# A change to a kernel

A Trainium2 kernel in Tile for eight cores. Each change is traced through the code before it is run; then its result is given, and at the end why.

## The inputs

From the reference program:

~~~python
D_MODEL = 1024
BATCH = 1
SEQ = 2048
DEPTH = 2
GRID_W = 64
CTX_LEN = 256
EPS = 1e-6
POOL_GROUPS = 4
POOL_WINDOWS = (2, 4, 8, 16)
POOL_WIDTH = D_MODEL // 4
POOL_GROUP_DIM = POOL_WIDTH // POOL_GROUPS
HEAD_DIM = 128
N_Q_HEADS = (D_MODEL - POOL_WIDTH) // HEAD_DIM
N_KV_HEADS = 2
ATT_WIDTH = N_Q_HEADS * HEAD_DIM
KV_WIDTH = N_KV_HEADS * HEAD_DIM
Q_BLOCK = 128
ROPE_THETA = 10000.0
ROPE_FREQS = HEAD_DIM // 4
EVEN_SPLITS = (POOL_WIDTH, 2 * POOL_WIDTH, 2 * POOL_WIDTH + ATT_WIDTH,
               2 * POOL_WIDTH + ATT_WIDTH + KV_WIDTH, 2 * POOL_WIDTH + ATT_WIDTH + 2 * KV_WIDTH)
EVEN_IN = 2 * POOL_WIDTH + 2 * ATT_WIDTH + 2 * KV_WIDTH
EVEN_MIX = POOL_WIDTH + ATT_WIDTH
HY_ORDER = 2
HY_WIDTH = 3 * D_MODEL // 4
HY_EMB = 33
HY_BANDS = (HY_EMB - 1) // 2
HY_HIDDEN = 64
HY_DECAY_TARGET = 1e-2
HY_FAST_DECAY = 0.3
HY_SLOW_DECAY = 1.5
FN_WIDTH = D_MODEL - HY_WIDTH
ODD_IN = (HY_ORDER + 2) * HY_WIDTH + 2 * FN_WIDTH
ODD_MIX = HY_WIDTH + FN_WIDTH
~~~

The reference program's inputs, by name, type and shape, before any split over the cores:

~~~text
x: bfloat16 [1, 2048, 1024]
c: bfloat16 [1, 1024]
ctx: bfloat16 [1, 256, 1024]
c_ctx: bfloat16 [1024]
w_mod: bfloat16 [2, 1024, 3072]
b_mod: bfloat16 [2, 3072]
norm_g: bfloat16 [2, 1024]
ev_w_in: bfloat16 [1, 1024, 2560]
ev_w_out: bfloat16 [1, 1024, 1024]
pool_w: bfloat16 [1, 4, 64, 64]
pool_scale: bfloat16 [1, 256]
q_norm_g: bfloat16 [1, 128]
k_norm_g: bfloat16 [1, 128]
od_w_in: bfloat16 [1, 1024, 3584]
od_w_out: bfloat16 [1, 1024, 1024]
hy_conv_w: bfloat16 [1, 3, 2304]
hy_conv_b: bfloat16 [1, 2304]
hy_w1: bfloat16 [1, 33, 64]
hy_b1: bfloat16 [1, 64]
hy_w2: bfloat16 [1, 64, 64]
hy_b2: bfloat16 [1, 64]
hy_w3: bfloat16 [1, 64, 3072]
hy_freq: bfloat16 [1, 64]
hy_skip: bfloat16 [1, 2, 768]
fn_w: bfloat16 [1, 256, 256]
final_g: bfloat16 [1024]
~~~

## The kernel

This version passes the check below. Parts that the changes do not touch are left out, as marked.

~~~python
import math
import numpy as np
import ml_dtypes
import concourse.bass as bass
import concourse.tile as tile
from concourse import mybir
BF = mybir.dt.bfloat16
FH = mybir.dt.float16
F32 = mybir.dt.float32
ALU = mybir.AluOpType
ACTF = mybir.ActivationFunctionType
AX = mybir.AxisListType
RG = [list(range(8))]
# ... lines 14 to 73 left out
def _fft_consts():
# ... lines 75 to 111 left out
    for r in range(16):
        f1 = r if r <= 8 else r - 8
        ph = 2 * np.pi * a16 * f1 / 16
# ... lines 115 to 119 left out
    for f1 in range(16):
        th = 2 * np.pi * ((b[:, None] * (f1 + 16 * f2[None, :])) % 2048) / 2048
# ... lines 122 to 126 left out
def _filter_consts():
    L = 2048
    t = np.linspace(0.0, 1.0, L, dtype=np.float32).astype(np.float64)[:, None]
    w = (2.0 * math.pi * np.arange(L) / L)[:, None]
    f = np.linspace(1e-4, 15, 16, dtype=np.float32).astype(np.float64)[None, :]
    emb = np.concatenate([t, np.cos(f * w), -np.sin(f * w)], -1)
    rev = (L - np.arange(L)) % L
    e2 = np.concatenate([emb.T, emb[rev].T], 0)
# ... lines 135 to 137 left out
    mx, mn = math.log(1e-2) / 0.3, math.log(1e-2) / 1.5
# ... lines 139 to 148 left out
def _fn_cs():
    k = np.arange(256)
    th = 2 * np.pi * (np.outer(k, k) % 256) / 256
    n = 1.0 / math.sqrt(2048.0 * 256.0)
    return np.stack([np.cos(th) * n, np.sin(th) * n], 1).reshape(256, 512)
def kernel(tc, ins, outs):
# ... lines 155 to 158 left out
    pid = nc.partition_id()
# ... lines 160 to 171 left out
    d_emb = inl("c_emb", embc)
    d_dec = inl("c_dec", dec)
    d_fcs = inl("c_fcs", _fn_cs())
    x, ctx = ins["x"], ins["ctx"]
# ... lines 176 to 178 left out
    with ExitStack() as st:
# ... lines 180 to 182 left out
        wk = st.enter_context(tc.sbuf_pool(name="work", bufs=2))
        dp = st.enter_context(tc.tile_pool(name="dram", bufs=1, space=bass.MemoryType.DRAM))
        pp = st.enter_context(tc.psum_pool(name="psum", bufs=1))
        def ps(shape, dt=F32, tag="s", name="ps"):
            bufs = {"s": 5, "t": 2, "o": 1}[tag]
            return pp.tile(shape, dt, tag=tag, name=name, bufs=bufs)
        def T(shape, dt=BF, name="t", tag=None, pool=None, **kw):
            return (pool or cp).tile(shape, dt, name=name, tag=tag or name, **kw)
        def RING(shape, name, dt=BF):
            return cp.tile(shape, dt, name=name, tag="ring", bufs=4)
        def BIG(shape, name, dt=BF):
            return cp.tile(shape, dt, name=name, tag="big6", bufs=4)
# ... lines 195 to 200 left out
        def dump(name, ap):
            if dbg is not None and name in dbg:
                shape = list(ap.shape)
                d = nc.dram_tensor("dbg_" + name, shape, ap.dtype)
                nc.sync.dma_start(out=d[tuple(slice(None) for _ in shape)], in_=ap)
        man = ExitStack()
        man.enter_context(tc.manual_schedule(engines={mybir.EngineType.PE, mybir.EngineType.Activation, mybir.EngineType.DVE, mybir.EngineType.Pool, mybir.EngineType.SP}))
        sync = nc.sync
        cc_raw = T([128, 2, 8], name="cc_raw")
        bm = T([1, 2, 384], name="bm")
        nc.scalar.dma_start(out=cc_raw[:, 0, :], in_=ins["c"][0, :].rearrange("(p k) -> p k", k=8))
        nc.scalar.dma_start(out=cc_raw[:, 1, :], in_=ins["c_ctx"][:].rearrange("(p k) -> p k", k=8))
# ... lines 213 to 218 stand in the diff
        sync.dma_start(out=cxt[:], in_=ctx[0, :, :])
        sm = T([128, 832], name="sm")
        sync.dma_start(out=sm[:], in_=d_sm[:, :])
        rows = T([95, 128], name="rows")
        sync.dma_start(out=rows[0:16, :], in_=ins["norm_g"][:, :].rearrange("l (k p) -> (l k) p", p=128))
        sync.dma_start(out=rows[90:91, :], in_=ins["q_norm_g"][:, :])
        sync.dma_start(out=rows[91:92, :], in_=ins["k_norm_g"][:, :])
# ... lines 226 to 249 stand in the diff
        def rpow(out_ap, ss_ap, inv_n, post=1.0):
            p, n = ss_ap.shape
            tmp = wk.tile([128, 16], F32, name="rpt")
            nc.vector.tensor_scalar(tmp[:p, :n], ss_ap, inv_n, 1e-6, op0=ALU.mult, op1=ALU.add)
            if post == 1.0:
# ... lines 255 to 260 left out
        nc.scalar.activation(cth[:], cc_raw[:], ACTF.Tanh, scale=0.5)
        cth2 = wk.tile([128, 2, 8], F32, name="cth2")
        nc.vector.tensor_scalar(cth2[:], cth[:], 0.5, 0.5, op0=ALU.mult, op1=ALU.add)
        cc = T([128, 8, 2], name="cc")
        nc.vector.tensor_tensor(cc[:].rearrange("p k s -> p s k"), cth2[:], cc_raw[:], op=ALU.mult)
        modp = T([128, 2, 2, 8, 2], F32, name="modp")
        gateb = T([128, 2, 1024], FH, name="gateb")
        m_alls = [None, None]
        def modulate_mm(l):
            m_loc = T([2, 384], FH, name="m_loc%d" % l)
            pm = ps([2, 384], tag="o")
            for k in range(8):
                nc.tensor.matmul(pm[:], cc[:, k, :], wm[:, l, k, :], start=(k == 0), stop=False)
            nc.tensor.matmul(pm[:], ones_b[0:1, 0:2], bm[0:1, l, :], start=False, stop=True)
            nc.vector.tensor_copy(m_loc[:], pm[:])
            return m_loc
        def modulate_x(l, m_loc):
            m_all = T([2, 8, 384], FH, name="m_all%d" % l, tag=("bigB", "hkT")[l])
            m_alls[l] = m_all
            with tc.collective(replica_groups=RG, shared_outs=[m_all[:]], sems=1) as c_:
                inc = c_.remote_dma_broadcast_einops(m_all[:], m_loc[:], remote_sem=c_.sems[0], repeat="R p f -> S p R f")
                c_.wait_inc(c_.sems[0], inc, acquire=[m_all[:]])
        def mrow(l, t):
            n0 = t * 128
            return m_alls[l][0:2, n0 // 384, n0 % 384:n0 % 384 + 128]
        def modparams(l):
            pm = ps([128, 16, 2], tag="o")
            for t in range(16):
                nc.tensor.matmul(pm[:, t, :], mrow(l, t), IDH[0:2, 0:2], start=True, stop=True)
            nc.vector.tensor_copy(modp[:, l, 0, :, :], pm[:, 0:8, :])
            sc1 = wk.tile([128, 8, 2], F32, name="sc1")
            nc.vector.tensor_scalar(sc1[:], pm[:, 8:16, :], 1.0, None, op0=ALU.add)
            nc.vector.tensor_tensor(modp[:, l, 1, :, :], sc1[:], prm[:, l * 8:(l + 1) * 8].unsqueeze(2).to_broadcast([128, 8, 2]), op=ALU.mult)
        def gates(l):
            for hh in range(2):
                pm = ps([128, 512], tag="t")
                for t in range(4):
# ... lines 298 to 305 stand in the diff
        nc.scalar.activation(sq_junk[0:32, :], cxt[:], ACTF.Square, accum_out=ss[0:32, 2:3])
        rs = T([128, 4], F32, name="rs")
        rpow(rs[:, 0:3], ss[:, 0:3], 1.0 / 1024)
        modulate_x(0, m_loc0)
        nc.gpsimd.memset(Wkv[0:1, 0, 256:257], 0.0)
        sync.dma_start(out=Wkv[:, :, 256:512], in_=w0v[:, :, 1536:1792])
# ... lines 312 to 319 stand in the diff
        nc.vector.tensor_copy(IDH[:], ID)
        IDF = T([128, 128], F32, name="IDF")
        nc.vector.tensor_copy(IDF[:], ID)
        prm = T([128, 95], F32, name="prm")
        pp_ = ps([128, 95], BF, tag="o")
        nc.tensor.transpose(pp_[:], rows[:], ID[0:95, 0:95])
        nc.vector.tensor_copy(prm[:], pp_[:])
        xn = T([128, 2, 1024], FH, name="xn", tag="yT")
        for q in range(2):
# ... lines 329 to 334 stand in the diff
            pt = ps([128, 2, 288], FH)
            pts.append(pt)
            for kk in range(2):
                k = k2 * 2 + kk
                for q in range(2):
                    nc.tensor.transpose(pt[:, kk, q * 128:(q + 1) * 128], xn[:, q, k * 128:(k + 1) * 128], IDH[:])
                nc.tensor.transpose(pt[:, kk, 256:288], cxn[:, k * 128:(k + 1) * 128], IDH[0:32, 0:32])
        modparams(0)
        for k2 in range(4):
            for kk in range(2):
                k = k2 * 2 + kk
                for (c0, c1, s_) in ((0, 256, 0), (256, 288, 1)):
                    if kk == 0:
                        nc.scalar.activation(hT[:, k, c0:c1], pts[k2][:, kk, c0:c1], ACTF.Identity, bias=modp[:, 0, 0, k, s_:s_ + 1], scale=modp[:, 0, 1, k, s_:s_ + 1])
                    else:
                        nc.vector.tensor_scalar(hT[:, k, c0:c1], pts[k2][:, kk, c0:c1], modp[:, 0, 1, k, s_:s_ + 1], modp[:, 0, 0, k, s_:s_ + 1], op0=ALU.mult, op1=ALU.add)
        dump("hT", hT[:])
        qg = prm[:, 90:92]
        Ct = T([128, 2, 288], F32, name="Ct", tag="Ct")
        rotg = T([128, 2, 128], FH, name="rotg")
# ... lines 355 to 357 left out
        KV = T([128, 1088], FH, name="KV", tag="KV")
# ... lines 359 to 363 left out
        for h in range(2):
# ... lines 365 to 368 left out
            kb = wk.tile([128, 288], FH, name="qb", tag="qb")
            nc.scalar.copy(kb[:], pk[:])
            sq = wk.tile([128, 288], BF, name="qsq", tag="qsq")
            nc.scalar.activation(sq[:], pk[:], ACTF.Square)
            kbs.append(kb)
            sqs.append(sq)
        def vproj(t, c0, n, out_ap, eng):
            m = 128 if t < 2 else 32
            pv = ps([128, 256], tag="t")
            for k in range(8):
                nc.tensor.matmul(pv[0:m, :], hT[:, k, t * 128:t * 128 + m], Wkv[:, k, c0:c0 + 256], start=(k == 0), stop=(k == 7))
# ... lines 380 to 384 left out
        for h in range(2):
            pr = ps([128, 288])
            nc.tensor.matmul(pr[:], rotg[:, 1, :], kbs[h][:], start=True, stop=True)
            for t in range(3):
                n = 128 if t < 2 else 32
                nc.tensor.matmul(kss[0:n, h * 3 + t:h * 3 + t + 1], sqs[h][:, t * 128:t * 128 + n], ones_b[:, 0:1], start=True, stop=True)
# ... lines 391 to 394 left out
            nc.gpsimd.tensor_tensor(kk_t[:, h, :], t1[:], t2[:], op=ALU.add)
# ... lines 396 to 400 left out
        cv = T([32, 256], FH, name="cv")
        vproj(2, 256, 256, cv[:], 0)
        ed_in = dp.tile([48, 256], FH, name="ed_in")
        ed_out = dp.tile([8, 48, 256], FH, name="ed_out")
        sync.dma_start(out=ed_in[0:32, :], in_=cv[:])
        av = T([128, 2, 256], FH, name="av")
# ... lines 407 to 418 left out
        KVa = T([128, 8, 1088], FH, name="KVa", tag="bigB")
        gates(0)
        edv = ed_out[:, :, :].rearrange("r a b -> (r a b)")
        with tc.collective(replica_groups=RG, shared_outs=[KVa[:], edv], sems=2) as c_:
            i1 = c_.remote_dma_broadcast_einops(KVa[:], KV[:], remote_sem=c_.sems[0], repeat="R p f -> S p R f")
            i2 = c_.remote_dma_broadcast_einops(edv, ed_in[:, :].rearrange("a b -> (a b)"), remote_sem=c_.sems[1], repeat="R c -> S (R c)")
            c_.wait_inc(c_.sems[0], i1, acquire=[KVa[:]])
            c_.wait_inc(c_.sems[1], i2, acquire=[edv])
        nc.gpsimd.memset(wm[0:1, 1, 0, 0:1], 0.0)
        sync.dma_start(out=wm[:, 1, :, :], in_=ins["w_mod"][1, :, :].rearrange("(p k) n -> p k n", k=8))
        qT = T([128, 6, 256], FH, name="qT", tag="qT")
        qss = ps([128, 16], tag="o")
        pend = None
        def q_rest(h, pk, kb, sq):
            pr = ps([128, 256])
            nc.tensor.matmul(pr[:], rotg[:, 0, :], kb[:, 0:256], start=True, stop=True)
            for t in range(2):
                nc.tensor.matmul(qss[:, h * 2 + t:h * 2 + t + 1], sq[:, t * 128:(t + 1) * 128], ones_b[:, 0:1], start=True, stop=True)
# ... lines 437 to 440 left out
            nc.vector.tensor_tensor(qT[:, h, :], t1[:, 0:256], t2[:, 0:256], op=ALU.add)
        for h in range(6):
# ... lines 443 to 445 left out
            kb = wk.tile([128, 288], FH, name="qb", tag="qb")
            nc.scalar.copy(kb[:, 0:256], pk[:])
            sq = wk.tile([128, 288], BF, name="qsq", tag="qsq")
            nc.scalar.activation(sq[:, 0:256], pk[:], ACTF.Square)
# ... lines 450 to 461 left out
        CV = T([128, 2, 256], FH, name="CV")
        for t in range(2):
            sync.dma_start(out=CV[:, t, :], in_=ed_out[t * 4:(t + 1) * 4, 0:32, :])
        halo = T([128, 256], FH, name="halo")
        sync.dma_start(out=halo[:], in_=ed_out[:, 32:48, :])
        pw = T([128, 2, 128], name="pw")
        nc.gpsimd.memset(pw[:], 0.0)
# ... lines 469 to 483 stand in the diff
        sync.dma_start(out=mskt[:], in_=d_msk[bass.ds(pid, 1), :, :].rearrange("o p f -> (o p) f"))
        def silu2(out_ap, in_ps, n, tag):
            th = wk.tile([128, 512], F32, name="sth", tag="sth")
            nc.scalar.activation(th[:, 0:n], in_ps, ACTF.Tanh, scale=0.5)
            nc.vector.scalar_tensor_tensor(out_ap, th[:, 0:n], 1.0, in_ps, op0=ALU.add, op1=ALU.mult)
# ... lines 489 to 498 left out
        yT = T([128, 8, 256], FH, name="yT", tag="yT")
        psc = T([128, 2], F32, name="psc")
        nc.vector.tensor_scalar(psc[:], prm[:, 88:90], 0.5, None, op0=ALU.mult)
        def u_bg(t, c0, c1):
            pv = ps([128, 512], tag="t")
            for k in range(8):
                nc.tensor.matmul(pv[:, 0:c1 - c0], hT[:, k, t * 128:(t + 1) * 128], Wb[:, k, c0:c1], start=(k == 0), stop=(k == 7))
            silu2(bg[:, t, c0:c1], pv[:, 0:c1 - c0], c1 - c0, "bg")
        def u_ag(g):
            pv = ps([128, 256], tag="t")
            for k in range(8):
                nc.tensor.matmul(pv[:], wap[:, k * 256 + g * 128:k * 256 + (g + 1) * 128], hT[:, k, 0:256], start=(k == 0), stop=(k == 7))
            silu2(ag[:, g, :], pv[:], 256, "ag")
        def u_pool(cg):
            pd = ps([128, 256], tag="t")
            for gi in range(2):
                g = cg * 2 + gi
                for t in range(3):
                    lh = av[:, t, g * 64:(g + 1) * 64] if t < 2 else halo[:, g * 64:(g + 1) * 64]
                    nc.tensor.matmul(pd[gi * 64:(gi + 1) * 64, :], lh, plb[:, g, t, :], start=(t == 0), stop=(t == 2))
            dT = wk.tile([128, 256], FH, name="dT", tag="qb")
            nc.scalar.copy(dT[:], pd[:])
# ... lines 521 to 570 stand in the diff
        sync.dma_start(out=wap[:, 2048:5120], in_=d_pool[bass.ds(pid, 1), :, :].rearrange("o p f -> (o p) f"))
        FB = T([128, 17, 3, 128], name="FB")
        sync.dma_start(out=FB[:].rearrange("p a b c -> p (a b c)"), in_=d_fb[:, :])
        wov = ins["ev_w_out"][0, :, :].rearrange("(k p) n -> p k n", p=128)
        wo0 = []
        for hh in range(2):
            w_ = RING([128, 8, 512], "wo0")
            sync.dma_start(out=w_[:], in_=wov[:, :, hh * 512:(hh + 1) * 512])
            wo0.append(w_)
        w1v = ins["od_w_in"][0, :, :].rearrange("(k p) n -> p k n", p=128)
        W1 = {}
        def ldw1(nm, c0, c1):
            W1[nm] = RING([128, 8, c1 - c0], "W1" + nm)
# ... lines 584 to 589 stand in the diff
                nc.tensor.matmul(sb[:, o:o + 256], qT[:, h, q * 128:(q + 1) * 128], kap, start=True, stop=True)
            return sb
        class Step:
            pass
        def att_max(s_, b):
            n = 512 if b < 4 else 256
            nc.vector.reduce_max(s_.mx5[:, b:b + 1], s_.S[b][:, 0:n], axis=AX.X)
        def att_bias(s_):
            mx = wk.tile([128, 2], F32, name="mx")
            hq = s_.h * 2 + s_.q
# ... lines 600 to 610 stand in the diff
            s_ = Step()
            s_.h, s_.q, s_.S = h, q, []
            s_.mx5 = wk.tile([128, 8], F32, name="mx5")
            return s_
        def att_T(s_, g3):
            if g3 == 0:
                s_.PT = BIG([128, 18, 128], "PT", FH)
            pt = ps([128, 6, 128], FH, tag="t")
            for i in range(6):
                kt = g3 * 6 + i
                nc.tensor.transpose(pt[:, i, :], s_.P[:, kt * 128:(kt + 1) * 128], IDH[:])
            return pt
        def att_pv(s_):
            po = ps([128, 128], tag="o")
            for kt in range(18):
                nc.tensor.matmul(po[:], s_.PT[:, kt, :], vtile(s_.h // 3, kt), start=(kt == 0), stop=(kt == 17))
            s_.po = po
        def att_norm(s_):
            li = wk.tile([128, 2], F32, name="li")
            nc.vector.reduce_sum(li[:, 0:1], s_.l5[:, 0:5], axis=AX.X)
            nc.vector.reciprocal(li[:, 1:2], li[:, 0:1])
# ... lines 632 to 644 stand in the diff
            att_max(cur, b)
# ... lines 646 to 652 stand in the diff
                    nxt.S.append(att_mm(nxt.h, nxt.q, b))
# ... lines 654 to 675 stand in the diff
            smax(4)
# ... lines 677 to 733 stand in the diff
        fcs = T([128, 2, 512], name="fcs", tag="cxt")
        nc.sync.dma_start(out=fcs[:], in_=d_fcs[:, :].rearrange("(k p) n -> p k n", p=128))
        fw = T([128, 2, 256], name="fw", tag="uF")
        nc.sync.dma_start(out=fw[:], in_=ins["fn_w"][0, :, :].rearrange("(k p) n -> p k n", p=128))
# ... lines 738 to 745 left out
        for q in range(2):
            sqj = wk.tile([128, 1024], BF, name="sqj", tag="sqj")
            nc.scalar.activation(sqj[:], x1[:, q, :], ACTF.Square, accum_out=ss1[:, q:q + 1])
        rs1 = T([128, 2], F32, name="rs1")
        rpow(rs1[:], ss1[:], 1.0 / 1024)
        xn1 = T([128, 2, 1024], FH, name="xn1", tag="yT")
        for q in range(2):
            nc.vector.tensor_scalar(xn1[:, q, :], x1[:, q, :], rs1[:, q:q + 1], None, op0=ALU.mult)
        Ee = T([8, 2, 1024], FH, name="Ee", tag="xt")
        with tc.collective(replica_groups=RG, shared_outs=[Ee[:]], sems=1) as c_:
            i1 = c_.remote_dma_broadcast_einops(Ee[:, 0, :], xn1[0:1, 0, :], remote_sem=c_.sems[0], repeat="R p d -> S (R p) d")
            i2 = c_.remote_dma_broadcast_einops(Ee[:, 1, :], xn1[127:128, 1, :], remote_sem=c_.sems[0], repeat="R p d -> S (R p) d")
            c_.wait_inc(c_.sems[0], i1 + i2, acquire=[Ee[:]])
        hT1 = T([128, 8, 258], FH, name="hT1", tag="hT")
        for k2 in range(4):
            pt = ps([128, 2, 256], FH, tag="t")
            for kk in range(2):
                k = k2 * 2 + kk
                for q in range(2):
                    nc.tensor.transpose(pt[:, kk, q * 128:(q + 1) * 128], xn1[:, q, k * 128:(k + 1) * 128], IDH[:])
            for kk in range(2):
                k = k2 * 2 + kk
                if kk == 0:
                    nc.scalar.activation(hT1[:, k, 1:257], pt[:, kk, :], ACTF.Identity, bias=modp[:, 1, 0, k, 0:1], scale=modp[:, 1, 1, k, 0:1])
                else:
                    nc.vector.tensor_scalar(hT1[:, k, 1:257], pt[:, kk, :], modp[:, 1, 1, k, 0:1], modp[:, 1, 0, k, 0:1], op0=ALU.mult, op1=ALU.add)
# ... lines 772 to 778 left out
        nc.vector.tensor_tensor(e2[:], e1[:], modp[:, 1, 0, :, 0:1].to_broadcast([128, 8, 2]), op=ALU.add)
        nc.vector.tensor_tensor(hT1[:, :, 0:258:257], e2[:], mskt[:].unsqueeze(1).to_broadcast([128, 8, 2]), op=ALU.mult)
# ... lines 781 to 785 left out
        gt = T([128, 8, 256], name="gt", tag="xt")
        Fd = dp.tile([64, 2048], BF, name="Fd")
        def a2a(src, nj, dst):
            dview = dst[:, :].rearrange("(j i) t -> j i t", i=16)
            with tc.collective(replica_groups=RG, shared_outs=[dview], sems=1) as c_:
                i1 = c_.remote_dma_broadcast_einops(dview, src, remote_sem=c_.sems[0], rearrange="R (S i) j t -> S j i (R t)", sizes={"S": 8, "i": 16, "R": 8})
                c_.wait_inc(c_.sems[0], i1, acquire=[dview])
        def conv_group(g):
            U = T([128, 6, 256], name="U%d" % g, tag=("qT", "bg", "qT")[g])
            for j in range(6):
                p_ = proj(("v", "x1", "x2")[g], j * 128, 0, 258)
                jj = g * 6 + j
                t1 = wk.tile([128, 256], F32, name="cv1", tag="qt1")
                nc.scalar.activation(t1[:], p_[:, 1:257], ACTF.Identity, bias=prm[:, 70 + jj:71 + jj], scale=prm[:, 34 + jj:35 + jj])
                t2 = wk.tile([128, 256], F32, name="cv2", tag="qt2")
                nc.vector.scalar_tensor_tensor(t2[:], p_[:, 0:256], prm[:, 16 + jj:17 + jj], t1[:], op0=ALU.mult, op1=ALU.add)
                nc.vector.scalar_tensor_tensor(U[:, j, :], p_[:, 2:258], prm[:, 52 + jj:53 + jj], t2[:], op0=ALU.mult, op1=ALU.add)
            D = dp.tile([96, 2048], BF, name="D%d" % g)
# ... lines 804 to 812 left out
        uF = T([128, 2, 256], name="uF", tag="uF")
        for j in range(2):
            p_ = proj("f", j * 128, 1, 257)
            evac(uF[:, j, :], p_[:, 0:256])
        PQ = T([128, 4, 256], name="PQ", tag="KV")
        for j in range(4):
            p_ = ps([128, 256])
            for k in range(2):
                nc.tensor.matmul(p_[:], FM[:, k, j * 128:(j + 1) * 128], uF[:, k, :], start=(k == 0), stop=(k == 1))
# ... lines 822 to 826 left out
        Kf = T([128, 17, 2, 192], name="Kf", tag="Kf")
        for o in range(2):
            hkT = T([128, 24, 128], name="hkT", tag="hkT")
            nc.gpsimd.dma_start(out=hkT[:], in_=hkd[o][:, :].rearrange("(q c) (a b) -> (c a) q b", c=4, b=128))
            Yk = BIG([128, 32, 96], "Yk")
            for g4 in range(6):
                py = ps([128, 4, 4, 32], tag="t")
                for i in range(4):
                    nc.tensor.matmul(py[:, i, :, :].rearrange("p c r -> p (c r)"), hkT[:, g4 * 4 + i, :], FA32, start=True, stop=True)
# ... lines 836 to 854 left out
        for hh in range(2):
            w_ = RING([128, 8, 512], "wo1")
            nc.sync.dma_start(out=w_[:], in_=ins["od_w_out"][0, :, :].rearrange("(k p) n -> p k n", p=128)[:, :, hh * 512:(hh + 1) * 512])
# ... lines 858 to 860 left out
        Rsrc = dp.tile([128, 2048], BF, name="Rsrc")
        Rdst = dp.tile([1024, 256], BF, name="Rdst")
        if True:
            YF = BIG([128, 16, 64], "YF")
# ... lines 865 to 869 left out
            OF = BIG([32, 128, 16], "OF")
# ... lines 871 to 888 left out
            for o in range(2):
                Y = BIG([128, 32, 96], "Y")
# ... lines 891 to 895 left out
                U = BIG([128, 96, 32], "Uu")
                for f2_ in range(9):
# ... lines 898 to 902 left out
                    zb = wk.tile([128, 2, 2, 96], BF, name="zb", tag="qb")
                    nc.scalar.copy(zb[:, 0:nf], pz[:, 0:nf])
                    Ko = Kf[:, fs[0]:fs[0] + nf, :, o * 96:(o + 1) * 96]
                    A = wk.tile([128, 2, 2, 96], BF, name="pA", tag="qsq")
                    nc.vector.tensor_tensor(A[:, 0:nf], zb[:, 0:nf], Ko, op=ALU.mult)
                    B = wk.tile([128, 2, 2, 96], BF, name="pB", tag="qt1")
                    nc.vector.tensor_tensor(B[:, 0:nf, 0, :], zb[:, 0:nf, 0, :], Ko[:, :, 1, :], op=ALU.mult)
                    nc.gpsimd.tensor_tensor(B[:, 0:nf, 1, :], zb[:, 0:nf, 1, :], Ko[:, :, 0, :], op=ALU.mult)
                    Pp = wk.tile([128, 2, 2, 96], BF, name="pP", tag="qt2")
                    nc.vector.tensor_tensor(Pp[:, 0:nf, 0, :], A[:, 0:nf, 0, :], A[:, 0:nf, 1, :], op=ALU.subtract)
                    nc.vector.tensor_tensor(Pp[:, 0:nf, 1, :], B[:, 0:nf, 0, :], B[:, 0:nf, 1, :], op=ALU.add)
# ... lines 914 to 926 left out
                UT = BIG([128, 24, 128], "UT")
                for g8 in range(3):
                    pt = ps([128, 8, 128], BF, tag="t")
                    for i in range(8):
                        q = g8 * 8 + i
                        nc.tensor.transpose(pt[:, i, :], U[:, q * 4:(q + 1) * 4, :].rearrange("p c r -> p (c r)"), ID)
                    evac(UT[:, g8 * 8:(g8 + 1) * 8, :], pt[:])
                Xg = Zx1 if o == 0 else Zx2
                zn = BIG([128, 12, 128], "zn%d" % o)
                for g3 in range(3):
                    pz = ps([128, 4, 128])
                    for hh in range(2):
                        nc.tensor.matmul(pz[hh * 64:(hh + 1) * 64, :, :].rearrange("p a b -> p (a b)"), WI, UT[:, g3 * 8 + hh:g3 * 8 + 8:2, :], start=True, stop=True)
# ... lines 940 to 944 left out
            with tc.collective(replica_groups=RG, shared_outs=[rv], sems=1) as c_:
                i1 = c_.remote_dma_broadcast_einops(rv, Rsrc[:, :].rearrange("(j i) t -> j i t", i=16), remote_sem=c_.sems[0], rearrange="R j i (S t) -> S (R i) j t", sizes={"S": 8, "R": 8})
                c_.wait_inc(c_.sems[0], i1, acquire=[rv])
            yr = BIG([128, 8, 256], "yr")
            nc.sync.dma_start(out=yr[:], in_=rv)
            yT1 = T([128, 8, 256], name="yT1", tag="yT")
# ... lines 951 to 957 stand in the diff
            nc.tensor.matmul(pf[:], ones_b[0:1, :], fgr[0:1, hh * 512:(hh + 1) * 512], start=True, stop=True)
            evac(fgb[:, hh * 512:(hh + 1) * 512], pf[:])
        ss2 = T([128, 2], F32, name="ss2")
        rs2 = T([128, 2], F32, name="rs2")
        for q in range(2):
            x2 = BIG([128, 1024], "x2", F32)
            fin = BIG([128, 1024], "fin")
            for hh in range(2):
                pw_ = ps([128, 512])
                for k in range(8):
                    nc.tensor.matmul(pw_[:], yT1[:, k, q * 128:(q + 1) * 128], wo1[hh][:, k, :], start=(k == 0), stop=(k == 7))
                tg = wk.tile([128, 512], F32, name="tg", tag="tg")
                nc.vector.tensor_tensor(tg[:], pw_[:], gateb[:, 1, hh * 512:(hh + 1) * 512], op=ALU.mult)
                nc.vector.tensor_tensor(x2[:, hh * 512:(hh + 1) * 512], tg[:], x1[:, q, hh * 512:(hh + 1) * 512], op=ALU.add)
            sqj = wk.tile([128, 1024], BF, name="sqj", tag="sqj")
            nc.scalar.activation(sqj[:], x2[:], ACTF.Square, accum_out=ss2[:, q:q + 1])
            rpow(rs2[:, q:q + 1], ss2[:, q:q + 1], 1.0 / 1024)
            nc.vector.scalar_tensor_tensor(fin[:], x2[:], rs2[:, q:q + 1], fgb[:], op0=ALU.mult, op1=ALU.mult)
            fall = T([128, 8, 1024], name="fall", tag="bigB")
            with tc.collective(replica_groups=RG, shared_outs=[fall[:]], sems=1) as c_:
                i1 = c_.remote_dma_broadcast_einops(fall[:], fin[:], remote_sem=c_.sems[0], repeat="R p d -> S p R d")
                c_.wait_inc(c_.sems[0], i1, acquire=[fall[:]])
# ... lines 980 to 987 left out
~~~

## The check

Each version is built for the chip and then run in the instruction-level simulator with its race detector on. The run must end, and the outputs must be finite and agree with the reference within bounds. A version can fail by a data race, a semaphore race, a deadlock, NaN or inf, wrong values, a read of memory that it has not written, or a refusal by the build. The simulator fills memory that was never written with NaN and refuses most reads of bytes that still belong to an earlier tile. Tile gives a tile its slot at its first write; tiles of one tag take their slots in the order in which the code first writes them, while other ready work may be reordered; a deadlock over slots is found when the kernel is built.

## Change 1, to the kernel above

~~~diff
--- before.py
+++ after.py
@@ -213,6 +213,13 @@
         wm = RING([128, 2, 8, 384], "wm")
         sync.dma_start(out=wm[:, 0, :, :], in_=ins["w_mod"][0, :, :].rearrange("(p k) n -> p k n", k=8))
         sync.dma_start(out=bm[:], in_=ins["b_mod"][:, :].unsqueeze(0))
+        emb = wk.tile([33, 2, 2, 256], BF, name="emb", tag="sqj")
+        sync.dma_start(out=emb[:].rearrange("p a b c -> p (a b c)"), in_=d_emb[bass.ds(pid, 1), :, :].rearrange("o p f -> (o p) f"))
+        w1s = T([33, 64], name="w1s")
+        w2s = T([128, 64], name="w2s")
+        sync.dma_start(out=w1s[:], in_=ins["hy_w1"][0, :, :])
+        for i in range(2):
+            sync.dma_start(out=w2s[64 * i:64 * (i + 1), :], in_=ins["hy_w2"][0, :, :])
         xt = T([128, 2, 1024], name="xt", tag="xt")
         sync.dma_start(out=xt[:], in_=x[0, :, :].rearrange("(q p) d -> p q d", p=128))
         cxt = T([32, 1024], name="cxt", tag="cxt")
@@ -226,24 +233,16 @@
         for a, nm in enumerate(("hy_freq", "hy_b1", "hy_b2")):
             for i in range(2):
                 nc.gpsimd.dma_start(out=rows[92 + a:93 + a, 64 * i:64 * (i + 1)], in_=ins[nm][0:1, :])
-        sync.dma_start(out=rows[16:70, :], in_=ins["hy_conv_w"][0, :, :].rearrange("t (j p) -> (t j) p", p=128))
-        sync.dma_start(out=rows[70:88, :], in_=ins["hy_conv_b"][0, :].rearrange("(j p) -> j p", p=128))
-        sync.dma_start(out=rows[88:90, :], in_=ins["pool_scale"][0, :].rearrange("(j p) -> j p", p=128))
         FA16, FA32, WI, FG, ID, rot = sm[:, 0:256], sm[:, 256:384], sm[:, 384:448], sm[:, 448:576], sm[:, 576:704], sm[:, 704:832]
         w0v = ins["ev_w_in"][0, :, :].rearrange("(k p) n -> p k n", p=128)
         Wkv = RING([128, 8, 768], "Wkv")
         sync.dma_start(out=Wkv[:, :, 0:256], in_=w0v[:, :, 1280:1536])
-        emb = wk.tile([33, 2, 2, 256], BF, name="emb", tag="sqj")
-        sync.dma_start(out=emb[:].rearrange("p a b c -> p (a b c)"), in_=d_emb[bass.ds(pid, 1), :, :].rearrange("o p f -> (o p) f"))
-        w1s = T([33, 64], name="w1s")
-        w2s = T([128, 64], name="w2s")
-        sync.dma_start(out=w1s[:], in_=ins["hy_w1"][0, :, :])
-        for i in range(2):
-            sync.dma_start(out=w2s[64 * i:64 * (i + 1), :], in_=ins["hy_w2"][0, :, :])
         ones_b = T([128, 128], name="ones_b")
         nc.vector.memset(ones_b[:], 1.0)
         nhalf = T([128, 16], F32, name="nhalf")
         nc.vector.memset(nhalf[:], -0.5)
+        ss = T([128, 4], F32, name="ss")
+        nc.vector.memset(ss[:, 2:3], 1.0)
         selg = T([2, 128], FH, name="selg")
         nc.vector.memset(selg[:], 0.0)
         nc.vector.memset(selg[0:1, :], 1.0)
@@ -298,8 +297,6 @@
                     nc.tensor.matmul(pm[:, t * 128:(t + 1) * 128], selg[:], mrow(l, 16 + hh * 4 + t), start=True, stop=True)
                 nc.scalar.copy(gateb[:, l, hh * 512:(hh + 1) * 512], pm[:])
         m_loc0 = modulate_mm(0)
-        ss = T([128, 4], F32, name="ss")
-        nc.vector.memset(ss[:, 2:3], 1.0)
         sq_junk = wk.tile([128, 1024], BF, name="sqj", tag="sqj")
         for q in range(2):
             nc.scalar.activation(sq_junk[:], xt[:, q, :], ACTF.Square, accum_out=ss[:, q:q + 1])
@@ -312,8 +309,22 @@
         sync.dma_start(out=Wkv[:, :, 512:768], in_=w0v[:, :, 0:256])
         cs = T([128, 2, 288], F32, name="cs", tag="cs")
         sync.dma_start(out=cs[:], in_=d_cs[bass.ds(pid, 1), :, :].rearrange("o p (a t) -> p (o a) t", a=2))
+        w3s = T([128, 2, 96], name="w3s")
+        sk0 = T([1, 2, 96], name="sk0")
+        for o in range(2):
+            for i in range(2):
+                c0 = (o * 2 + i) * 768
+                sync.dma_start(out=w3s[64 * i:64 * (i + 1), o, :].rearrange("p (j i) -> p j i", i=16),
+                               in_=ins["hy_w3"][0, :, c0:c0 + 768].rearrange("p (j s) -> p j s", s=128)[:, :, bass.ds(pid * 16, 16)])
+            sync.dma_start(out=sk0[:, o, :].rearrange("p (j i) -> p j i", i=16),
+                           in_=ins["hy_skip"][0, o:o + 1, :].rearrange("p (j s) -> p j s", s=128)[:, :, bass.ds(pid * 16, 16)])
+        sync.dma_start(out=rows[16:70, :], in_=ins["hy_conv_w"][0, :, :].rearrange("t (j p) -> (t j) p", p=128))
+        sync.dma_start(out=rows[70:88, :], in_=ins["hy_conv_b"][0, :].rearrange("(j p) -> j p", p=128))
+        sync.dma_start(out=rows[88:90, :], in_=ins["pool_scale"][0, :].rearrange("(j p) -> j p", p=128))
         Wq = RING([128, 8, 768], "Wq")
         sync.dma_start(out=Wq[:], in_=w0v[:, :, 512:1280])
+        decay = T([96, 2, 2048], name="decay", tag="x1")
+        sync.dma_start(out=decay[:].rearrange("p a b -> p (a b)"), in_=d_dec[bass.ds(pid, 1), :, :].rearrange("o p f -> (o p) f"))
         Wb = RING([128, 8, 768], "Wb")
         sync.dma_start(out=Wb[:], in_=w0v[:, :, 1792:2560])
         IDH = T([128, 128], FH, name="IDH")
@@ -329,6 +340,43 @@
             nc.vector.tensor_scalar(xn[:, q, :], xt[:, q, :], rs[:, q:q + 1], None, op0=ALU.mult)
         cxn = T([32, 1024], FH, name="cxn", tag="cxn")
         nc.vector.tensor_scalar(cxn[:], cxt[:], rs[0:32, 2:3], None, op0=ALU.mult)
+        def u_h2a():
+            fpf_ = fpf
+            nc.vector.tensor_scalar(fpf_[:, 0:1], prm[:, 92:93], 1.0 / (2 * math.pi), None, op0=ALU.mult)
+            nc.vector.tensor_scalar(fpf_[:, 1:3], prm[:, 93:95], fpf_[:, 0:1], None, op0=ALU.mult)
+            p1 = ps([128, 256], tag="t")
+            for i in range(2):
+                for hl in range(2):
+                    nc.tensor.matmul(p1[64 * i:64 * (i + 1), :], w1s[:], emb[:, i, hl, :], start=(hl == 0), stop=(hl == 1))
+            sin_layer(h1f[:], p1[:], 1)
+            nc.vector.tensor_copy(h1h[:], h1f[:])
+            nc.vector.tensor_tensor(h1l[:], h1f[:], h1h[:], op=ALU.subtract)
+        def u_h2b():
+            p2 = ps([128, 256], tag="t")
+            for i in range(2):
+                sl = slice(64 * i, 64 * (i + 1))
+                nc.tensor.matmul(p2[sl, :], w2s[sl, :], h1h[sl, :], start=True, stop=False)
+                nc.tensor.matmul(p2[sl, :], w2s[sl, :], h1l[sl, :], start=False, stop=True)
+            sin_layer(h2l[:], p2[:], 2)
+        fpf = T([128, 4], F32, name="fpf")
+        MAGIC = 12582912.0
+        def sin_layer(out_t, pmm, bcol):
+            u = wk.tile([128, 256], F32, name="fu", tag="sth")
+            nc.vector.tensor_scalar(u[:], pmm, fpf[:, 0:1], fpf[:, bcol:bcol + 1], op0=ALU.mult, op1=ALU.add)
+            r = wk.tile([128, 256], F32, name="fr", tag="tg")
+            nc.vector.tensor_scalar(r[:], u[:], MAGIC, None, op0=ALU.add)
+            nc.vector.scalar_tensor_tensor(u[:], r[:], MAGIC, u[:], op0=ALU.subtract, op1=ALU.subtract)
+            nc.scalar.activation(out_t, u[:], ACTF.Sin, scale=-6.2831850)
+        h1f = wk.tile([128, 256], F32, name="h1f", tag="tg")
+        h1h = T([128, 256], name="h1h")
+        h1l = T([128, 256], name="h1l", tag="cv")
+        h2l = T([128, 256], name="h2l", tag="uF")
+        u_h2a()
+        u_h2b()
+        h2a = T([128, 8, 256], name="h2a", tag="Kf")
+        with tc.collective(replica_groups=RG, shared_outs=[h2a[:]], sems=1) as c_:
+            inc = c_.remote_dma_broadcast_einops(h2a[:], h2l[:], remote_sem=c_.sems[0], repeat="R p f -> S p R f")
+            c_.wait_inc(c_.sems[0], inc, acquire=[h2a[:]])
         hT = T([128, 8, 288], FH, name="hT", tag="hT")
         pts = []
         for k2 in range(4):
@@ -469,15 +517,6 @@
         for g in range(4):
             o = (g % 2) * 64
             sync.dma_start(out=pw[o:o + 64, g // 2, o:o + 64], in_=ins["pool_w"][0, g, :, :])
-        w3s = T([128, 2, 96], name="w3s")
-        sk0 = T([1, 2, 96], name="sk0")
-        for o in range(2):
-            for i in range(2):
-                c0 = (o * 2 + i) * 768
-                sync.dma_start(out=w3s[64 * i:64 * (i + 1), o, :].rearrange("p (j i) -> p j i", i=16),
-                               in_=ins["hy_w3"][0, :, c0:c0 + 768].rearrange("p (j s) -> p j s", s=128)[:, :, bass.ds(pid * 16, 16)])
-            sync.dma_start(out=sk0[:, o, :].rearrange("p (j i) -> p j i", i=16),
-                           in_=ins["hy_skip"][0, o:o + 1, :].rearrange("p (j s) -> p j s", s=128)[:, :, bass.ds(pid * 16, 16)])
         selt = T([8, 4], name="selt")
         sync.dma_start(out=selt[:], in_=d_sel[bass.ds(pid, 1), :, :].rearrange("o p f -> (o p) f"))
         mskt = T([128, 2], F32, name="mskt")
@@ -521,50 +560,8 @@
             py = ps([128, 256], tag="t")
             nc.tensor.matmul(py[:], pw[:, cg, :], dT[:], start=True, stop=True)
             nc.vector.scalar_tensor_tensor(yT[:, cg, :], py[:], psc[:, cg:cg + 1], ag[:, cg, :], op0=ALU.mult, op1=ALU.mult)
-        def u_mod1a():
-            ml[0] = modulate_mm(1)
-        def u_h2a():
-            fpf_ = fpf
-            nc.vector.tensor_scalar(fpf_[:, 0:1], prm[:, 92:93], 1.0 / (2 * math.pi), None, op0=ALU.mult)
-            nc.vector.tensor_scalar(fpf_[:, 1:3], prm[:, 93:95], fpf_[:, 0:1], None, op0=ALU.mult)
-            p1 = ps([128, 256], tag="t")
-            for i in range(2):
-                for hl in range(2):
-                    nc.tensor.matmul(p1[64 * i:64 * (i + 1), :], w1s[:], emb[:, i, hl, :], start=(hl == 0), stop=(hl == 1))
-            sin_layer(h1f[:], p1[:], 1)
-            nc.vector.tensor_copy(h1h[:], h1f[:])
-            nc.vector.tensor_tensor(h1l[:], h1f[:], h1h[:], op=ALU.subtract)
-        def u_h2b():
-            p2 = ps([128, 256], tag="t")
-            for i in range(2):
-                sl = slice(64 * i, 64 * (i + 1))
-                nc.tensor.matmul(p2[sl, :], w2s[sl, :], h1h[sl, :], start=True, stop=False)
-                nc.tensor.matmul(p2[sl, :], w2s[sl, :], h1l[sl, :], start=False, stop=True)
-            sin_layer(h2l[:], p2[:], 2)
-        fpf = T([128, 4], F32, name="fpf")
-        MAGIC = 12582912.0
-        def sin_layer(out_t, pmm, bcol):
-            u = wk.tile([128, 256], F32, name="fu", tag="sth")
-            nc.vector.tensor_scalar(u[:], pmm, fpf[:, 0:1], fpf[:, bcol:bcol + 1], op0=ALU.mult, op1=ALU.add)
-            r = wk.tile([128, 256], F32, name="fr", tag="tg")
-            nc.vector.tensor_scalar(r[:], u[:], MAGIC, None, op0=ALU.add)
-            nc.vector.scalar_tensor_tensor(u[:], r[:], MAGIC, u[:], op0=ALU.subtract, op1=ALU.subtract)
-            nc.scalar.activation(out_t, u[:], ACTF.Sin, scale=-6.2831850)
-        h1f = wk.tile([128, 256], F32, name="h1f", tag="tg")
-        h1h = T([128, 256], name="h1h")
-        h1l = T([128, 256], name="h1l", tag="cv")
-        h2l = T([128, 256], name="h2l", tag="uF")
-        u_h2a()
-        u_h2b()
-        h2a = T([128, 8, 256], name="h2a", tag="Kf")
-        m_loc1 = modulate_mm(1)
-        m_all1 = T([2, 8, 384], FH, name="m_all1", tag="hkT")
-        m_alls[1] = m_all1
-        with tc.collective(replica_groups=RG, shared_outs=[h2a[:], m_all1[:]], sems=2) as c_:
-            inc = c_.remote_dma_broadcast_einops(h2a[:], h2l[:], remote_sem=c_.sems[0], repeat="R p f -> S p R f")
-            inc2 = c_.remote_dma_broadcast_einops(m_all1[:], m_loc1[:], remote_sem=c_.sems[1], repeat="R p f -> S p R f")
-            c_.wait_inc(c_.sems[0], inc, acquire=[h2a[:]])
-            c_.wait_inc(c_.sems[1], inc2, acquire=[m_all1[:]])
+        def u_mod1():
+            modulate_x(1, modulate_mm(1))
         wap = RING([128, 5120], "wap")
         sync.dma_start(out=wap[:, 0:2048].rearrange("p (k n) -> p k n", k=8), in_=w0v[:, :, 256:512])
         plb = wap[:, 2048:5120].rearrange("p (a b c) -> p a b c", a=4, b=3)
@@ -584,6 +581,37 @@
             nc.sync.dma_start(out=W1[nm][:], in_=w1v[:, :, c0:c1])
         ldw1("v", 0, 768)
         ldw1("f", 3072, 3584)
+        u_bg(0, 0, 512)
+        u_bg(0, 512, 768)
+        psk = ps([96, 2], tag="o")
+        for o in range(2):
+            nc.tensor.matmul(psk[:, o:o + 1], sk0[0:1, o, :], ones_b[0:1, 0:1], start=True, stop=True)
+        skt = T([96, 2], F32, name="skt")
+        nc.vector.tensor_copy(skt[:], psk[:])
+        hkd = [dp.tile([96, 4096], BF, name="hkd%d" % o) for o in range(2)]
+        nrm = T([96, 2, 4], F32, name="nrm")
+        for o in range(2):
+            hk = [BIG([96, 2048], "hk") for i in range(2)]
+            for i in range(2):
+                for ch in range(4):
+                    p3 = ps([96, 512])
+                    nc.tensor.matmul(p3[:], w3s[64 * i:64 * (i + 1), o, :], h2a[64 * i:64 * (i + 1), ch * 2:(ch + 1) * 2, :].rearrange("p a b -> p (a b)"), start=True, stop=True)
+                    nc.vector.tensor_tensor(hk[i][:, ch * 512:(ch + 1) * 512], p3[:], decay[:, i, ch * 512:(ch + 1) * 512], op=ALU.mult)
+                hj = wk.tile([96, 1024], BF, name="hj", tag="sqj")
+                for c2 in range(2):
+                    nc.scalar.activation(hj[:], hk[i][:, c2 * 1024:(c2 + 1) * 1024], ACTF.Abs, accum_out=nrm[:, o, i * 2 + c2:i * 2 + c2 + 1])
+            nr = wk.tile([96, 4], F32, name="nr")
+            nc.vector.reduce_sum(nr[:, 0:1], nrm[:, o, :], axis=AX.X)
+            nc.vector.tensor_scalar(nr[:, 1:2], nr[:, 0:1], 1e-6, None, op0=ALU.add)
+            nc.vector.reciprocal(nr[:, 2:3], nr[:, 1:2])
+            k0 = wk.tile([96, 1], F32, name="k0")
+            nc.vector.scalar_tensor_tensor(k0[:], hk[0][:, 0:1], nr[:, 2:3], skt[:, o:o + 1], op0=ALU.mult, op1=ALU.add)
+            for i in range(2):
+                nc.vector.tensor_scalar(hk[i][:], hk[i][:], nr[:, 2:3], None, op0=ALU.mult)
+            nc.vector.tensor_copy(hk[0][:, 0:1], k0[:])
+            nc.vector.memset(hk[1][:, 0:1], 0.0)
+            for i in range(2):
+                nc.gpsimd.dma_start(out=hkd[o][:, i * 2048:(i + 1) * 2048], in_=hk[i][:])
         def att_mm(h, q, b):
             sb = ps([128, 512])
             for (o, kap) in kslice(h // 3, b):
@@ -600,11 +628,12 @@
             nc.vector.reduce_max(mx[:, 0:1], s_.mx5[:, 0:5], axis=AX.X)
             nc.vector.tensor_scalar(mx[:, 1:2], mx[:, 0:1], nrq[:, hq:hq + 1], None, op0=ALU.mult)
             s_.mx = mx
-        def att_exp(s_):
+        def att_exp(s_, b0, b1):
             hq = s_.h * 2 + s_.q
-            s_.P = BIG([128, 2304], "P", FH)
-            s_.l5 = wk.tile([128, 8], F32, name="l5")
-            for b in range(5):
+            if b0 == 0:
+                s_.P = BIG([128, 2304], "P", FH)
+                s_.l5 = wk.tile([128, 8], F32, name="l5")
+            for b in range(b0, b1):
                 n = 512 if b < 4 else 256
                 nc.scalar.activation(s_.P[:, b * 512:b * 512 + n], s_.S[b][:, 0:n], ACTF.Exp, bias=s_.mx[:, 1:2], scale=rq[:, hq:hq + 1], accum_out=s_.l5[:, b:b + 1])
         def new_step(h, q):
@@ -632,13 +661,22 @@
             s_.yb = wk.tile([128, 128], FH, name="yb")
             nc.vector.scalar_tensor_tensor(s_.yb[:], s_.po[:], li[:, 1:2], bg[:, s_.q, s_.h * 128:(s_.h + 1) * 128], op0=ALU.mult, op1=ALU.mult)
         def att_yT(s_):
-            pt = ps([128, 128], FH, tag="t")
+            pt = ps([128, 128], FH, tag="o")
             nc.tensor.transpose(pt[:], s_.yb[:], IDH[:])
             nc.scalar.activation(yT[:, 2 + s_.h, s_.q * 128:(s_.q + 1) * 128], pt[:], ACTF.Copy, scale=0.5)
+        x1 = T([128, 2, 1024], F32, name="x1")
+        def u_wo(q, hh, n2):
+            c0 = hh * 512 + n2 * 256
+            pw_ = ps([128, 256], tag="t")
+            for k in range(8):
+                nc.tensor.matmul(pw_[:], yT[:, k, q * 128:(q + 1) * 128], wo0[hh][:, k, n2 * 256:(n2 + 1) * 256], start=(k == 0), stop=(k == 7))
+            tg = wk.tile([128, 512], F32, name="tg", tag="tg")
+            nc.vector.tensor_tensor(tg[:, 0:256], pw_[:], gateb[:, 0, c0:c0 + 256], op=ALU.mult)
+            nc.gpsimd.tensor_tensor(x1[:, q, c0:c0 + 256], tg[:, 0:256], xt[:, q, c0:c0 + 256], op=ALU.add)
         steps = [(h, q) for q in range(2) for h in range(6)]
-        fill = {0: [lambda: u_bg(0, 0, 512)], 1: [lambda: u_bg(0, 512, 768)], 2: [lambda: u_ag(0)], 3: [lambda: u_ag(1)],
-                4: [lambda: u_bg(1, 0, 512)], 5: [lambda: u_bg(1, 512, 768)], 6: [lambda: u_pool(0)], 7: [lambda: u_pool(1)],
-                8: [lambda: modparams(1)], 9: [lambda: gates(1)]}
+        fill = {1: [u_mod1], 2: [lambda: u_bg(1, 0, 256)], 3: [lambda: u_bg(1, 256, 512)], 4: [lambda: u_bg(1, 512, 768)],
+                5: [lambda: u_ag(0)], 6: [lambda: u_ag(1)], 7: [lambda: u_pool(0)], 8: [lambda: u_pool(1)],
+                9: [lambda: modparams(1), lambda: gates(1)], 10: [lambda: u_wo(0, 0, 0), lambda: u_wo(0, 0, 1)], 11: [lambda: u_wo(0, 1, 0), lambda: u_wo(0, 1, 1)]}
         cur = new_step(*steps[0])
         for b in range(5):
             cur.S.append(att_mm(cur.h, cur.q, b))
@@ -646,7 +684,7 @@
         att_bias(cur)
         prev = None
         for i_ in range(len(steps)):
-            att_exp(cur)
+            att_exp(cur, 0, 2)
             nxt = new_step(*steps[i_ + 1]) if i_ + 1 < len(steps) else None
             def smm(b):
                 if nxt:
@@ -654,22 +692,23 @@
             def smax(b):
                 if nxt:
                     att_max(nxt, b)
-            if i_ == 0:
-                for f in fill.get(0, []):
-                    f()
+            for f in fill.get(i_, []):
+                f()
+            att_exp(cur, 2, 5)
             smm(0)
             smm(1)
             smax(0)
             p0 = att_T(cur, 0)
-            if prev is not None:
-                att_yT(prev)
             smax(1)
             nc.vector.tensor_copy(cur.PT[:, 0:6, :], p0[:])
+            if prev is not None:
+                att_norm(prev)
+                att_yT(prev)
             smm(2)
             p1 = att_T(cur, 1)
             smax(2)
+            nc.vector.tensor_copy(cur.PT[:, 6:12, :], p1[:])
             smm(3)
-            nc.vector.tensor_copy(cur.PT[:, 6:12, :], p1[:])
             smax(3)
             smm(4)
             p2 = att_T(cur, 2)
@@ -677,57 +716,17 @@
             if nxt:
                 att_bias(nxt)
             nc.scalar.copy(cur.PT[:, 12:18, :], p2[:])
-            if i_ > 0:
-                for f in fill.get(i_, []):
-                    f()
             att_pv(cur)
-            att_norm(cur)
             prev = cur
             cur = nxt
+        att_norm(prev)
         att_yT(prev)
         dump("yT", yT[:])
         man.close()
         man = st.enter_context(tc.manual_schedule(engines={mybir.EngineType.SP}))
-        decay = T([96, 2, 2048], name="decay", tag="bigB")
-        nc.sync.dma_start(out=decay[:].rearrange("p a b -> p (a b)"), in_=d_dec[bass.ds(pid, 1), :, :].rearrange("o p f -> (o p) f"))
-        psk = ps([96, 2])
-        for o in range(2):
-            nc.tensor.matmul(psk[:, o:o + 1], sk0[0:1, o, :], ones_b[0:1, 0:1], start=True, stop=True)
-        skt = T([96, 2], F32, name="skt")
-        nc.vector.tensor_copy(skt[:], psk[:])
-        hkd = [dp.tile([96, 4096], BF, name="hkd%d" % o) for o in range(2)]
-        nrm = T([96, 2, 4], F32, name="nrm")
-        for o in range(2):
-            hk = [BIG([96, 2048], "hk") for i in range(2)]
-            for i in range(2):
-                for ch in range(4):
-                    p3 = ps([96, 512])
-                    nc.tensor.matmul(p3[:], w3s[64 * i:64 * (i + 1), o, :], h2a[64 * i:64 * (i + 1), ch * 2:(ch + 1) * 2, :].rearrange("p a b -> p (a b)"), start=True, stop=True)
-                    nc.vector.tensor_tensor(hk[i][:, ch * 512:(ch + 1) * 512], p3[:], decay[:, i, ch * 512:(ch + 1) * 512], op=ALU.mult)
-                hj = wk.tile([96, 1024], BF, name="hj", tag="sqj")
-                for c2 in range(2):
-                    nc.scalar.activation(hj[:], hk[i][:, c2 * 1024:(c2 + 1) * 1024], ACTF.Abs, accum_out=nrm[:, o, i * 2 + c2:i * 2 + c2 + 1])
-            nr = wk.tile([96, 4], F32, name="nr")
-            nc.vector.reduce_sum(nr[:, 0:1], nrm[:, o, :], axis=AX.X)
-            nc.vector.tensor_scalar(nr[:, 1:2], nr[:, 0:1], 1e-6, None, op0=ALU.add)
-            nc.vector.reciprocal(nr[:, 2:3], nr[:, 1:2])
-            k0 = wk.tile([96, 1], F32, name="k0")
-            nc.vector.scalar_tensor_tensor(k0[:], hk[0][:, 0:1], nr[:, 2:3], skt[:, o:o + 1], op0=ALU.mult, op1=ALU.add)
-            for i in range(2):
-                nc.gpsimd.tensor_scalar(hk[i][:], hk[i][:], nr[:, 2:3], None, op0=ALU.mult)
-            nc.vector.tensor_copy(hk[0][:, 0:1], k0[:])
-            nc.vector.memset(hk[1][:, 0:1], 0.0)
-            for i in range(2):
-                nc.gpsimd.dma_start(out=hkd[o][:, i * 2048:(i + 1) * 2048], in_=hk[i][:])
-        x1 = T([128, 2, 1024], F32, name="x1")
-        for q in range(2):
-            for hh in range(2):
-                pw_ = ps([128, 512])
-                for k in range(8):
-                    nc.tensor.matmul(pw_[:], yT[:, k, q * 128:(q + 1) * 128], wo0[hh][:, k, :], start=(k == 0), stop=(k == 7))
-                tg = wk.tile([128, 512], F32, name="tg", tag="tg")
-                nc.vector.tensor_tensor(tg[:], pw_[:], gateb[:, 0, hh * 512:(hh + 1) * 512], op=ALU.mult)
-                nc.gpsimd.tensor_tensor(x1[:, q, hh * 512:(hh + 1) * 512], tg[:], xt[:, q, hh * 512:(hh + 1) * 512], op=ALU.add)
+        for hh in range(2):
+            for n2 in range(2):
+                u_wo(1, hh, n2)
         dump("x1", x1[:])
         ldw1("g", 2304, 3072)
         ldw1("x1", 768, 1536)
@@ -951,7 +950,7 @@
             nc.vector.scalar_tensor_tensor(yT1[:], yr[:], 0.5, gt[:], op0=ALU.mult, op1=ALU.mult)
             dump("yT1", yT1[:])
         fgr = T([1, 1024], name="fgr", tag="cxn")
-        nc.gpsimd.dma_start(out=fgr[:], in_=ins["final_g"][:].unsqueeze(0))
+        nc.sync.dma_start(out=fgr[:], in_=ins["final_g"][:].unsqueeze(0))
         fgb = T([128, 1024], name="fgb", tag="cxt")
         for hh in range(2):
             pf = ps([128, 512])
~~~

### Trace

1. The hunks in order, without judgement.
   - Loads: `emb` (tag "sqj"), `w1s` and `w2s` move up the SP queue.
   - `rows[16:90]` loads move down, and `ss` with its memset moves up.
   - `w3s`, `sk0` and `decay` (tag now "x1", before "bigB") load ahead of `Wb`.
   - `u_h2a`, `u_h2b` and `sin_layer` move before `hT`. The `h2a` collective runs alone with `sems=1`.
   - `u_mod1` replaces the straight-line `modulate_mm(1)` and its exchange. It becomes fill 1.
   - The `hk` filter block and `u_bg(0, ...)` move ahead of attention, `psk` goes to PSUM tag "o", and the `hk` scaling goes from gpsimd to vector.
   - `att_exp` is split in two.
   - `att_yT` takes tag "o" instead of "t".
   - `u_wo` is new, with fills 10 and 11, and `x1` is declared earlier.
   - Fills all run between the two `att_exp` halves.
   - `att_norm` moves from after `att_pv(cur)` to the next trip.
   - `fgr` loads from SP.

2. Do `emb`, `w1s` and `w2s` still precede their reads? Their SP loads come first, and `emb` and `sq_junk` take the two "sqj" slots. The next user, `hj`, comes after `u_h2a` has read `emb`. Two buffers suffice.

3. Is `rows` complete before `nc.tensor.transpose(pp_[:], rows[:], ID[0:95, 0:95])`? The three moved loads stand before `Wq`, and the transpose comes after `Wb`. They now sit on SP behind the Wkv load that the gpsimd memset gates. That memset follows `modulate_x(0, m_loc0)`, which needs `cc`, `wm[:, 0]`, `bm` and `ones_b`, none of which come from `rows`. No cycle there.

4. Are the names in the moved filter functions bound? `fpf`, `sin_layer`, `h1f`, `h1h`, `h1l` and `h2l` are all assigned before `u_h2a()` is called, and `prm` is copied before. The "tg" tiles are r, h1f, r in first-write order. The second r takes the first r's slot, whose last read is the `scalar_tensor_tensor` before the Sin. `h1l` (tag "cv") is now written before `cv` and read in `u_h2b`, so `cv` simply waits for that.

5. `decay` is [96, 2, 2048] bf16, 8192 bytes a partition; `x1` is [128, 2, 1024] F32, also 8192. `decay` is last read in the `hk` loop. `x1` is first written in `u_wo(0, 0, 0)` at trip 10, so the shared tag orders them and needs no more space.

6. The `hk` block: four BIG tiles of 4096 bytes over four slots. P of trip 0 takes one when its `hkd` DMA has read it. `k0` reads `hk[0][:, 0:1]` before the in-place vector scaling, and the column is rewritten afterwards, as before. Each `p3` goes to tag "s" with 5 slots and is read by one DVE multiply with one PSUM input, so this operand form is legal.

7. The ring has 4 slots: `wm`, `Wkv`, `Wq`, `Wb`. `wap` and the first `wo0` take `Wkv`'s and `Wq`'s slots once their projections are done. The second `wo0` must wait for `wm` (fill 1) or `Wb` (fill 4), W1v for the next, and W1f for `wap` (fill 8). SP therefore stalls through attention. No attention instruction printed waits for a load behind those stalls except `u_wo` at trip 10, and both `wo0` loads stand in front of `ldw1`. This holds if fill 1 and fill 4 run.

8. `u_wo(0, ...)` at trip 10 reads `yT[:, k, 0:128]`. Steps 0 to 5 are q = 0. Head 5 is transposed at trip 6, and `u_pool` writes k = 0 and 1 at trips 7 and 8. All are written first.

9. PSUM tag "s" in the split exponent: `smm(0)` needs the slot of `cur.S[0]`, read by `att_exp(cur, 0, 2)`. `smm(2)` and later need slots read by `att_exp(cur, 2, 5)`, which is in front of them. Ordered.

10. PSUM tag "o" has one buffer: `bufs = {"s": 5, "t": 2, "o": 1}[tag]`. Its users, in code order across attention:
    - Before the loop: `psk`, released by `nc.vector.tensor_copy(skt[:], psk[:])`.
    - Trip 0: `fill` has no key 0. `att_pv(cur)` writes `po = ps([128, 128], tag="o")`. The reader is `att_norm`, in `s_.po[:]`, and it now runs on the next trip.
    - Trip 1: `att_exp(cur, 0, 2)`, then `for f in fill.get(i_, []): f()` runs `u_mod1`, which calls `modulate_mm(1)`, whose first line after `m_loc` is `pm = ps([2, 384], tag="o")`.
    - Still trip 1, later: `att_norm(prev)` reads trip 0's `po`, then `att_yT(prev)` takes "o".

11. Can `pm` get the slot? `po` of trip 0 still has a traced reader, the `scalar_tensor_tensor` in `att_norm(prev)`, so the one slot is free only after that DVE instruction. `nc.tensor.matmul(pm[:], cc[:, k, :], wm[:, l, k, :], ...)` waits on it. Next on DVE comes `nc.vector.tensor_copy(m_loc[:], pm[:])`, which waits on those matmuls. `att_norm`'s DVE instructions stand behind that copy in the code.

12. Might DVE take `att_norm` first? The block is under `tc.manual_schedule(engines={... PE, Activation, DVE, Pool, SP})`, and `man.close()` comes only after the loop, so DVE keeps code order. The Trainium skill's PSUM page also gives VectorE's queue as strict FIFO. The cycle is then closed: `pm` matmul waits for `att_norm`'s read of `po`; that read is behind the `m_loc` copy on DVE; the copy waits for the `pm` matmul. No core-to-core event enters into it.

13. Could the old order explain this away? There, `att_norm(cur)` stood directly after `att_pv(cur)`, so `po` was read before any later "o" tile, and `modulate_mm(1)` ran before attention. Both protections were removed here.

14. The rest, briefly. Trip 9 repeats it: `modparams(1)` takes `pm` with tag "o" while trip 8's `po` awaits `att_norm(prev)`, and its DVE copies again precede that read. The other fills use tag "t": `u_bg`, `u_ag`, `u_pool`, `u_wo` and `gates`. Each is evacuated by instructions directly after its matmuls, so two slots serve. The `pt` of `att_yT` in "o" follows `att_norm` and is read by an ACT copy before the next `att_pv`. That order is consistent.

15. Weighing: loads, filter and `u_wo` close on the lines named. The single "o" slot at trip 1 forms a cycle on every schedule that keeps DVE and PE in code order. It is met when slots are given out, before any values exist, so a deadlock found when the kernel is built is the forecast.

Verdict before the run: it deadlocks (chance of passing: 4 in 100).

### Result

The version deadlocked.

~~~text
concourse.bass_interp.DeadlockException: Deadlock detected!
Tile wo0_650 (needed by I-651, InstDMACopy from kernel.py::575) is waiting for a slot of tag 'ring' of pool 'const' (bufs=4); all of that tag's slots are held by Wb_209, wap_643, wm_118, wo0_648.
Tile hkT_2245 (needed by I-2246, InstDMACopy from kernel.py::829) is waiting for a slot of tag 'hkT' (without tag= or offset=, a tile's tag is its name) of pool 'const' (bufs=1); all of that tag's slots are held by m_all1_891.
Tile ps_880 (needed by I-881, InstMatmult from kernel.py::272) is waiting for a slot of tag 'o' of pool 'psum' (bufs=1); all of that tag's slots are held by ps_855.
If the tiles on a line above must be live at the same time, raise bufs= for their tag or give some of them another tag.
Core 0, ins I-653, InstDMACopy from kernel.py::581 deadlocked waiting for instruction I-651, InstDMACopy from kernel.py::575 to start in instruction I-653
Core 0, ins I-655, InstDMACopy from kernel.py::581 deadlocked waiting for instruction I-653, InstDMACopy from kernel.py::581 to start in instruction I-655
Core 0, ins I-882, InstMatmult from kernel.py::272 deadlocked waiting for instruction I-881, InstMatmult from kernel.py::272 to start in instruction I-882
Core 0, ins I-883, InstMatmult from kernel.py::272 deadlocked waiting for instruction I-882, InstMatmult from kernel.py::272 to start in instruction I-883
Core 0, ins I-889, InstMatmult from kernel.py::273 deadlocked waiting for instruction I-888, InstMatmult from kernels/tile_own_7
~~~

## Trying a fix

Steps 10 to 12 found it: ps_880 is fill 1's `pm` in `modulate_mm`, and ps_855, holding the one "o" slot, is trip 0's `po`. Ring and hkT waits follow; the message is cut. `att_norm(prev)` must precede the fills, which also mends step 14's trip 9.

~~~diff
--- before.py
+++ after.py
@@ -693,4 +693,6 @@
                 if nxt:
                     att_max(nxt, b)
+            if prev is not None:
+                att_norm(prev)
             for f in fill.get(i_, []):
                 f()
@@ -703,5 +705,4 @@
             nc.vector.tensor_copy(cur.PT[:, 0:6, :], p0[:])
             if prev is not None:
-                att_norm(prev)
                 att_yT(prev)
             smm(2)
~~~

`po` is now read on DVE before `pm` is written at trips 1 and 9, and `pm` is copied out before `att_yT` takes "o". No tile is added; `l5` still has at most two live tiles. Fill 1 frees `wm`, fill 4 `Wb`, and `modparams` with `gates` frees `m_all1`, so the other two waits should clear. The remaining risk is a fault in the moved exchanges or loads that the build's deadlock hid. Chance of passing: 83 in 100.

The patched version passed the check.

The pass confirms that reading `po` before the fills removes the wait at trip 1, and the build now goes through at trip 9; the version was not run on a chip. The patch cures the fault but orders the read ahead of every trip's fills, giving up part of the later `att_norm`. The "must" in the paragraph before the patch is too strong: moving `pm` off tag "o" in `modulate_mm` and `modparams` is another place to mend.

## Why change 1 failed

The rule that decides the case: a tile keeps its slot until its last reader has run, so in a one-buffer tag no later tile may be needed by work that stands in front of that reader on an in-order engine. It comes from the code's `bufs` and `tc.manual_schedule` lists and from the message. Before the change `att_norm(cur)` directly followed `att_pv(cur)`, and `modulate_mm(1)` ran before attention.

On a chip. The build stops while the instructions are being ordered, so no program exists and nothing reaches a chip.

The trace in hindsight. The forecast was right, and steps 10 to 12 decided it.

Step 7 is false where it says nothing waits behind the SP stalls "except `u_wo` at trip 10". Trip 10 calls `u_wo(0, 0, ...)`, which reads the first `wo0`; the stalled second one is read by `u_wo(0, 1, ...)` at trip 11.

Step 14's repeat, `modparams(1)` at trip 9, was not run by itself; in the patched version `att_norm(prev)` stands before that fill too. The pass also answers the doubts about the moved filter work, `decay` in tag "x1" and the split exponent, as far as the check goes.

To carry over. When the reader of a one-buffer PSUM tile is moved to a later loop trip, list every tile of that tag first written in between, fills included, and check that the delayed reader does not stand, through any in-order engine, behind one of their writers or readers.
